# A change to a kernel

A Trainium2 kernel in raw Bass. Each change is traced through the code before it is run; then its result is given, and at the end why.

## The inputs

From the reference program:

~~~python
D_MODEL = 1024
BATCH = 1
SEQ = 512
DEPTH = 1
N_META = 16
ATT_HEADS = 8
ATT_HEAD_DIM = D_MODEL // 16
ATT_WIDTH = ATT_HEADS * ATT_HEAD_DIM
KV_LATENT = D_MODEL // 8
IDX_HEADS = 4
IDX_DIM = D_MODEL // 16
TOPK_MAX = 256
Q_BLOCK = 128
ML_HEADS = 4
ML_V_DIM = D_MODEL // 8
ML_QK_DIM = ML_V_DIM // 2
ML_WIDTH = ML_HEADS * ML_V_DIM
ML_CHUNK = 64
CONV_WIDTH = 4
GATE_SOFTCAP = 15.0
M_INIT = -1e30
D_FF = ((8 * D_MODEL // 3 + 255) // 256) * 256
LN_EPS = 1e-5
IN_SIZES = (ATT_WIDTH, KV_LATENT, IDX_HEADS * IDX_DIM, IDX_DIM, IDX_HEADS,
            2 * ML_HEADS * ML_QK_DIM, ML_WIDTH, ML_WIDTH, ML_HEADS, ML_HEADS)
D_IN = sum(IN_SIZES)
kernel_name = "hymba_dsa_mlstm_macaron_deepnorm"
_drawn_inputs = setup_inputs
def setup_inputs(seed: int = 0) -> dict:
    key = jax.random.key(seed)
    ks = jax.random.split(key, 24)
    beta = (8 * DEPTH) ** -0.25
    f32 = jnp.float32
    def nrm(k, shape, scale):
        return jax.random.normal(k, shape, f32) * scale
    return {
        "x": nrm(ks[0], (BATCH, SEQ, D_MODEL), 1.0),
        "meta_tokens": nrm(ks[1], (N_META, D_MODEL), 1.0),
        "ln1_g": 1.0 + nrm(ks[2], (DEPTH, D_MODEL), 0.02),
        "ln1_b": nrm(ks[3], (DEPTH, D_MODEL), 0.02),
        "ffn1_w_gate": nrm(ks[4], (DEPTH, D_MODEL, D_FF), D_MODEL ** -0.5),
        "ffn1_w_up": nrm(ks[5], (DEPTH, D_MODEL, D_FF), D_MODEL ** -0.5),
        "ffn1_w_down": nrm(ks[6], (DEPTH, D_FF, D_MODEL), D_FF ** -0.5 * beta),
        "w_in": nrm(ks[7], (DEPTH, D_MODEL, D_IN), D_MODEL ** -0.5),
        "w_uk": nrm(ks[8], (DEPTH, ATT_HEADS, ATT_HEAD_DIM, KV_LATENT), ATT_HEAD_DIM ** -0.5),
        "w_uv": nrm(ks[9], (DEPTH, ATT_HEADS, KV_LATENT, ATT_HEAD_DIM), KV_LATENT ** -0.5),
        "kv_norm_g": 1.0 + nrm(ks[10], (DEPTH, KV_LATENT), 0.02),
        "conv_w": nrm(ks[11], (DEPTH, CONV_WIDTH, 2 * ML_HEADS * ML_QK_DIM), CONV_WIDTH ** -0.5),
        "b_igate": nrm(ks[12], (DEPTH, ML_HEADS), 0.1),
        "b_fgate": jnp.linspace(3.0, 6.0, ML_HEADS, dtype=f32)[None, :] + nrm(ks[13], (DEPTH, ML_HEADS), 0.1),
        "ml_norm_g": 1.0 + nrm(ks[14], (DEPTH, ML_WIDTH), 0.02),
        "w_out": nrm(ks[15], (DEPTH, D_MODEL, D_MODEL), D_MODEL ** -0.5 * beta),
        "ln2_g": 1.0 + nrm(ks[16], (DEPTH, D_MODEL), 0.02),
        "ln2_b": nrm(ks[17], (DEPTH, D_MODEL), 0.02),
        "ffn2_w_gate": nrm(ks[18], (DEPTH, D_MODEL, D_FF), D_MODEL ** -0.5),
        "ffn2_w_up": nrm(ks[19], (DEPTH, D_MODEL, D_FF), D_MODEL ** -0.5),
        "ffn2_w_down": nrm(ks[20], (DEPTH, D_FF, D_MODEL), D_FF ** -0.5 * beta),
        "ln3_g": 1.0 + nrm(ks[21], (DEPTH, D_MODEL), 0.02),
        "ln3_b": nrm(ks[22], (DEPTH, D_MODEL), 0.02),
    }
def setup_inputs(seed=0):
    import zlib
    import numpy as np
    out = dict(_drawn_inputs(seed))
    spreads = {}
    factors = {'kv_norm_g': 8.0,
     'b_igate': 64.0,
     'ml_norm_g': 44.838,
     'ln2_g': 2.832,
     'ln2_b': 2.835,
     'ln3_g': 7.568,
     'ln3_b': 7.78}
    for name, (base, spread) in spreads.items():
        noise = np.random.default_rng([zlib.crc32(name.encode()), seed]).standard_normal(out[name].shape)
        drawn = base * np.exp(spread * noise) if base else spread * noise
        out[name] = __import__('jax').numpy.asarray(drawn.astype(out[name].dtype))
    for name, factor in factors.items():
        out[name] = (out[name] * factor).astype(out[name].dtype)
    return out
~~~

## The kernel

This version passes the check below. Parts that the changes do not touch are left out, as marked.

~~~python
from contextlib import ExitStack
import numpy as np
import concourse.bass as bass
from concourse import mybir
F32 = mybir.dt.float32
F32R = mybir.dt.float32r
ALU = mybir.AluOpType
ACT = mybir.ActivationFunctionType
AX = mybir.AxisListType
P = 128
D = 1024
KT = D // P
N_META = 16
SEQ = 512
T = N_META + SEQ
# ... lines 16 to 20 left out
TOPK = min(256, SEQ // 4)
ML_H, ML_DV = 4, 128
# ... lines 23 to 28 left out
K_SCALE = 64 ** -0.5
START = [0] + [N_META + P * j for j in range(4)]
ROWS = [N_META] + [P] * 4
NT = len(START)
END = [s + r for s, r in zip(START, ROWS)]
C_QA, C_CKV, C_QI, C_KI, C_WI = 0, 512, 640, 896, 960
C_QK, C_V, C_O, C_IF = 964, 1476, 1988, 2500
S_KI, S_WI, S_IF = 128, 192, 248
UW = 2048
# ... lines 38 to 40 left out
FFN_UNITS = FT + 2 * KT
MIX_UNITS = 14
UNIT0 = {0: 0, 2: FFN_UNITS + MIX_UNITS}
MIX0 = FFN_UNITS
# ... lines 45 to 50 stand in the diff
NV = V_CONV + CONV * 4
WARM_START, WARM_NORM = 10, 32
MASKED, TAKEN, UNPICKED = -2.0e38, -3.0e38, -1.0e30
def build(nc, a, out):
    ctx = ExitStack()
    with ctx:
        def sb(name, shape, dt=F32, scope=ctx):
            return scope.enter_context(nc.sbuf_tensor(name, shape, dt))
# ... lines 59 to 65 stand in the diff
        wraw = sb("wraw", [P, 2, UW])
        whi = sb("whi", [P, 2, UW], F32R)
        wlo = sb("wlo", [P, 2, UW], F32R)
        sil = sb("sil", [P, 2, T])
        ht = sb("ht", [P, 2, T])
        ident = sb("ident", [P, P])
# ... lines 72 to 95 left out
        with ExitStack() as s:
            qi = sb("qi", [P, 4, T], F32, s)
            qa = sb("qa", [P, 4, T], F32, s)
            ql = sb("ql", [P, ATT_H, T], F32, s)
            ct = sb("ct", [P, T], F32, s)
            cs = sb("cs", [P, NT, 256], F32, s)
            wuk = sb("wuk", [P, 4, LAT], F32, s)
# ... lines 103 to 109 stand in the diff
            kvg = sb("kvg", [P, LAT], F32, s)
            bg = sb("bg", [P, 8], F32, s)
# ... lines 112 to 118 stand in the diff
            nmax = sb("nmax", [P, NT, ATT_H], F32, s)
            rsum = sb("rsum", [P, NT, ATT_H], F32, s)
            rinv = sb("rinv", [P, NT, ATT_H], F32, s)
            bst = sb("bst", [P, ML_H * 4, 6], F32, s)
            mv = sb("mv", [P, ML_H * 4, 2], F32, s)
            mls = sb("mls", [P, 3, ML_H * 4], F32, s)
# ... lines 125 to 128 left out
        bst3 = sil[:, 0, 0:4 * KT * 6].rearrange("p (j n) -> p j n", j=4)
        mv3 = sil[:, 0, 192:200].rearrange("p (j n) -> p j n", j=4)
        sd3, rstd3 = sil[:, 0, 200:204], sil[:, 0, 204:208]
        SC_OFF = [None] + [sum(END[1:j]) for j in range(1, NT)]
        kit = qi[:, 2, :]
        wt_flat = ql[:, :, :].rearrange("p h t -> p (h t)")
# ... lines 135 to 151 stand in the diff
        yatt = qk_flat[:, 1024:1536]
        ig_row, lf_row = ht[0:4, 0, :], ht[0:4, 1, :]
        def yml(h):
            return (ht if h < 2 else rows)[:, h % 2, N_META:T]
        b_row, m_row = rows[0:4, 0, :], rows[0:4, 1, :]
# ... lines 157 to 171 left out
        w_lo = sem("w_lo")
        w_used = sem("w_used")
# ... lines 174 to 181 left out
        half_done = sem("half_done")
        proj_evac = sem("proj_evac")
        par_in = sem("par_in")
        pad_ready = sem("pad_ready")
# ... lines 186 to 191 left out
        dv = sem("dv")
# ... lines 193 to 206 left out
        tok_turned = sem("tok_turned")
        tok_ready = sem("tok_ready")
# ... lines 209 to 218 stand in the diff
        ml_var = sem("ml_var")
        ml_sd = sem("ml_sd")
# ... lines 221 to 272 left out
        def _(sp):
# ... lines 274 to 321 left out
            def mixer():
                for n in range(MIX_UNITS):
# ... lines 324 to 334 left out
                    if n < N_PROJ:
                        c0 = {0: C_QI, 2: C_QA, 3: C_QA + 256, 4: C_QK, 5: C_QK + 256, 6: C_V, 7: C_V + 256,
                              8: C_O, 9: C_O + 256}[n]
                        src = w_in[:, :, c0:c0 + 256]
                    else:
                        src = w_out[:, :, (n - N_PROJ) * 256:(n - N_PROJ + 1) * 256]
# ... lines 341 to 368 left out
        def _(pool):
            n_pl = [0]
            def link(ins):
                n_pl[0] += 1
                ins.then_inc(pl, 1)
                pool.wait_ge(pl, n_pl[0])
            def constants():
                link(pool.memset(ident[:, :], 0.0))
                pool.affine_select(out=ident[:, :], in_=ident[:, :], compare_op=ALU.not_equal, fill=1.0,
                                   base=0, pattern=[[-1, P]], channel_multiplier=1).then_inc(const_ready, 1)
# ... lines 379 to 383 left out
            def sums(p):
# ... lines 385 to 387 left out
                else:
                    pool.wait_ge(nm_spread, ML_H)
                    pool.wait_ge(tok_turned, 1)
                    pool.wait_ge(yml_lo, ML_H)
# ... lines 392 to 395 left out
                def add(m, sq_slot, n):
                    pool.wait_ge(s["z_done"], n)
                    pool.tensor_tensor(zs, zs, flat(x[:, m, :], p), ALU.add).then_inc(s["zsum_done"], 1)
                    pool.wait_ge(s["sq_done"], n)
                    pool.tensor_tensor(ss, ss, flat(sil[:, sq_slot, :], p), ALU.add).then_inc(s["sums_done"], 1)
# ... lines 401 to 413 left out
            def mix_lo(n):
                u = MIX0 + n
                pool.wait_ge(w_hi, u + 1)
                pool.tensor_tensor(wlo[:, u % 2, :], wraw[:, u % 2, :], whi[:, u % 2, :].bitcast(F32), ALU.subtract)\
                    .then_inc(w_lo, 1)
            def mixer():
                pool.wait_ge(w_used, FFN_UNITS)
                pool.memset(up[:, :, 0:CONV - 1], 0.0).then_inc(pad_ready, 1)
                link(pool.memset(sel, 0.0))
# ... lines 423 to 429 stand in the diff
                mix_lo(3)
                for j in range(1, NT):
                    pool.wait_ge(acc_done, 4 * j)
# ... lines 433 to 460 stand in the diff
            sums(0)
            mixer()
            sums(1)
            mix_lo(MIX_UNITS + 1)
            norm_lo(1)
            for i, q in enumerate(POOL_HALVES):
# ... lines 467 to 469 left out
                pool.tensor_tensor(half_row(zrow, q), half_row(zrow, q), gb[:, 1, 512:1024], ALU.add).then_inc(out_pool, 1)
        @block.scalar
        def _(act):
            n_ac = [0]
            def link(ins):
                n_ac[0] += 1
                ins.then_inc(ac, 1)
                act.wait_ge(ac, n_ac[0])
            def hi(u, s, width, late, first=False):
                act.wait_ge(raw_in[s], landed(u, s, late))
                if not first:
                    act.wait_ge(w_used, u - 1)
                act.activation(whi[:, s, 0:width], wraw[:, s, 0:width], ACT.Copy).then_inc(w_hi, 1)
            def input_hi():
                for k in range(KT):
                    if k == 1:
                        act.wait_ge(gate0_in, 16)
                        act.activation(whi[:, 0, 0:HALF_W], wraw[:, 0, 0:HALF_W], ACT.Copy).then_inc(gate0_hi, 1)
                    if k == KT // 2:
                        act.wait_ge(raw_in[0], 32)
                        act.activation(whi[:, 0, HALF_W:UW], wraw[:, 0, HALF_W:UW], ACT.Copy).then_inc(w_hi, 1)
# ... lines 491 to 493 left out
                    act.activation(xh[:, k, :], x[:, k, :], ACT.Copy).then_inc(xin_hi, 1)
# ... lines 495 to 558 left out
            def proj_out(n, src, dst, func=ACT.Copy):
                filled(act, n)
                act.activation(dst, src, func).then_inc(proj_evac, 1)
            def mixer():
# ... lines 563 to 565 left out
                for n, (j0, j1) in ((2, (0, 4)), (3, (4, 5))):
                    filled(act, n)
                    src = ps[:, 0:2, :] if n == 2 else ps[:, 2, 0:256]
                    dst = cs[:, j0:j1, :].rearrange("p j n -> p (j n)")
                    act.activation(halves(dst) if n == 2 else dst, src, ACT.Copy).then_inc(proj_evac, 1)
# ... lines 571 to 573 left out
                for c in range(2):
# ... lines 575 to 577 left out
                    act.activation(kit[r, END[3]:T], ps[r, 5 + 2 * c, 0:P], ACT.Copy).then_inc(ki_ready, 1)
                proj_out(4, ps[:, 0, :], qa[:, 0, N_META:T])
                for k in range(4 * (NT - 1)):
# ... lines 581 to 584 left out
                    src = keys(ROWS[j], END[j], 4 + 2 * (k % 2))
                    dst = like_keys(sil[0:ROWS[j], k % 2, 0:END[j]], END[j])
                    act.activation(dst, src, ACT.Relu).then_inc(relu_done, 1)
# ... lines 588 to 591 left out
                proj_out(5, ps[:, 2, :], qa[:, 1, N_META:T])
                act.wait_ge(ct_turned, 1)
                act.activation(ct[:, 0:END[3]], ps[:, 4, 0:END[3]], ACT.Copy)
                act.activation(ct[:, END[3]:T], ps[:, 5, 0:P], ACT.Copy).then_inc(ct_ready, 1)
                hi(MIX0 + 4, 0, UW, False)
                for c in range(2):
# ... lines 598 to 644 stand in the diff
                        act.activation(mls[:, 0, :], mls[:, 0, :], ACT.Sqrt).then_inc(ml_sd, 1)
                    act.wait_ge(ql_done, h + 1)
                    act.activation(ql[:, h, N_META:T], ps[:, 4 + h % 4, :], ACT.Copy).then_inc(ql_ready, 1)
# ... lines 648 to 653 left out
            def mlstm_hi(h):
                act.wait_ge(yml_ready, h + 1)
                act.activation(xh[:, 4 + h, N_META:T], yml(h), ACT.Copy).then_inc(yml_hi, 1)
            def attention():
                def exps(G, qs):
                    j, g = 1 + G // 2, G % 2
                    n = END[j]
                    for q in qs:
                        k = 4 * G + q
                        h = 4 * g + q
                        act.wait_ge(nmax_ready, k + 1)
                        if q == 0 and G >= 2:
                            act.wait_ge(pt_turned, TP0[G - 1])
                        if q == 0 and G == 1:
                            act.wait_ge(hn_turned, ML_H)
                        act.activation(pbuf[G % 2][:, q, 0:n], sil[:, k % 2, 0:n], ACT.Exp,
                                       bias=nmax[:, j, h:h + 1], scale=ATT_SCALE,
                                       accum_out=rsum[:, j, h:h + 1]).then_inc(p_ready, 1)
# ... lines 672 to 721 left out
        def _(pe):
            def split_product(s, col, k, b, first, last, data, p=0, passes=(0, 1, 2)):
                w_h, w_l = whi[:, s, col:col + P], wlo[:, s, col:col + P]
                a_h, a_l = data
                for n, (w, v) in enumerate(((w_h, a_h), (w_l, a_h), (w_h, a_l))):
                    if n in passes:
                        for e, width, mov in moving(v[:, k, :], p):
                            mm = pe.matmul(ps[:, b + e, 0:width], w, mov, start=(first and n == 0), stop=(last and n == 2))
                return mm
            X = (xh, xl)
# ... lines 732 to 832 left out
            def by_feature(n, use, mc, p=0):
                u = MIX0 + n
                for k in range(KT):
                    mm = split_product(u % 2, k * 256 + mc * P, k, 2 * (use % 2), k == 0, k == KT - 1, X, p)
                mm.then_inc(w_used if use % 2 else half_done, 1)
# ... lines 838 to 844 left out
            def bank_pair_free(use):
                if use >= 2:
                    pe.wait_ge(proj_evac, use - 1)
            def unit(n, p=0):
                pe.wait_ge(w_lo, MIX0 + n + 1)
                for c in range(2):
                    bank_pair_free(2 * n + c)
                    by_feature(n, 2 * n + c, c, p)
# ... lines 853 to 863 left out
            def mixer():
# ... lines 865 to 880 left out
                for c in range(2):
                    for j in range(NT):
                        b, o = (4 + 2 * c, START[j]) if j < 4 else (5 + 2 * c, 0)
                        c0 = S_KI - 64 * c
# ... lines 885 to 891 left out
                for k in range(4 * (NT - 1)):
                    j, h = 1 + k // 4, k % 4
                    r0, n = 64 * (h % 2), END[j]
# ... lines 895 to 905 left out
                mm.then_inc(w_used, 1)
                pe.wait_ge(w_lo, MIX0 + 4)
# ... lines 908 to 916 left out
                def turn_rows(src, b):
                    for j in range(NT):
                        dst = ps[0:4, b, START[j]:END[j]] if j < 4 else ps[0:4, b + 1, 0:P]
                        mm = pe.transpose(dst, src[0:ROWS[j], j, 0:4], ident[0:ROWS[j], 0:ROWS[j]])
                    mm.then_inc(row_turned, 1)
                turn_rows(gate, 6)
                pe.wait_ge(ct_ready, 1)
                turn_rows(gate2, 4)
# ... lines 925 to 950 stand in the diff
                        if (n, c) > (N_PROJ + 1, 0):
                            out_product(n, c, MLSTM_K, True)
                        if (n, c) == (N_PROJ, 0):
# ... lines 954 to 956 left out
            def out_product(n, c, ks, first):
                m = 2 * (n - N_PROJ) + c
                s = (MIX0 + n) % 2
                if first:
                    pe.wait_ge(w_lo, MIX0 + n + 1)
                    if m >= 4:
                        pe.wait_ge(F[1]["z_done"], m - 3)
                for k in ks:
# ... lines 965 to 1017 stand in the diff
                        mm = pe.transpose(ps[:, h, j * P:(j + 1) * P], nums[:, h, j, 0:ML_DV], ident[:, :])
                    mm.then_inc(hn_turned, 1)
            def attention():
                def scores(k):
                    j, h = 1 + k // ATT_H, k % ATT_H
                    n = END[j]
                    if k < 3:
                        pe.wait_ge(ql_ready, (5, 7, ATT_H)[k])
                    if k >= 2:
                        pe.wait_ge(s_masked, k - 1)
                    parts = 1 if n <= 512 else 2
                    w = n // parts
                    for e in range(parts):
                        mm = pe.matmul(ps[:, 4 + 2 * (k % 2) + e, 0:w], ql[:, h, START[j]:END[j]],
                                       ct[:, e * w:(e + 1) * w], start=True, stop=True)
                    mm.then_inc(s_done, 1)
# ... lines 1034 to 1105 left out
        def _(dve):
            n_dv = [0]
            def link(ins):
                n_dv[0] += 1
                ins.then_inc(dv, 1)
                dve.wait_ge(dv, n_dv[0])
# ... lines 1112 to 1193 left out
            def norm_rows():
                dve.wait_ge(bst3_done, 4 * KT)
                for j in range(4):
                    ins = dve.bn_aggr(mv3[:, j, :], bst3[:, j, :])
# ... lines 1198 to 1239 left out
            def index_scores():
# ... lines 1241 to 1253 left out
                dve.tensor_tensor(cmat, cmat, kvg[:, :].unsqueeze(1).broadcast_to([P, NT, LAT]), ALU.mult).then_inc(c_ready, 1)
                for k in range(4 * (NT - 1)):
# ... lines 1256 to 1258 left out
                    src = sil[:, k % 2, 0:END[j]]
                    if h == 0:
                        dve.tensor_scalar(dst, src, wi[:, j, 0:1], None, ALU.mult).then_inc(acc_done, 1)
                    else:
                        dve.wait_ge(acc_done, k)
                        dve.scalar_tensor_tensor(dst, src, wi[:, j, h:h + 1], dst, ALU.mult, ALU.add).then_inc(acc_done, 1)
            def select(j, r0=0, r1=TOPK // 8):
                w = sc[:, SC_OFF[j]:SC_OFF[j] + END[j]]
                dve.wait_ge(idx_masked, j)
                for r in range(r0, r1):
                    link(dve.max(top8[:, r % 2, :], w))
                    link(dve.match_replace(w, top8[:, r % 2, :], w, TAKEN))
                if r1 == TOPK // 8:
                    dve.tensor_scalar(w, w, (MASKED + TAKEN) / 2, UNPICKED, ALU.is_gt, ALU.mult).then_inc(bias_ready, 1)
            def gate_rows():
                link(dve.memset(m_row, 0.0))
                def fetch(row, b, c):
                    dve.tensor_scalar(row[:, 0:END[3]], ps[0:4, b, 0:END[3]], c, None, ALU.mult)
                    return dve.tensor_scalar(row[:, END[3]:T], ps[0:4, b + 1, 0:P], c, None, ALU.mult)
                dve.wait_ge(row_turned, 1)
                link(fetch(ig_row, 6, SOFTCAP))
                dve.wait_ge(row_turned, 2)
                link(fetch(lf_row, 4, -1.0))
                link(dve.tensor_tensor_scan(b_row, lf_row, m_row, 0.0, ALU.add, ALU.add))
# ... lines 1283 to 1288 stand in the diff
                    dve.wait_ge(proj_evac, 8 + c + 1)
                    for t in range(CONV):
                        tap = vec[:, V_CONV + 4 * t + c:V_CONV + 4 * t + c + 1]
                        src = up[:, c, t:t + T]
                        if t == 0:
                            ins = dve.tensor_scalar(qk[:, c, :], src, tap, None, ALU.mult)
                        else:
                            ins = dve.scalar_tensor_tensor(qk[:, c, :], src, tap, qk[:, c, :], ALU.mult, ALU.add)
                        if t < CONV - 1:
                            link(ins)
# ... lines 1299 to 1340 stand in the diff
                den = nums[:, :, :, ML_DV]
                link(dve.scalar_tensor_tensor(hj(mls[:, 0, :]), den, -1.0, den, ALU.mult, ALU.max))
                link(dve.tensor_tensor(hj(mls[:, 0, :]), hj(mls[:, 0, :]), em, ALU.max))
                link(dve.reciprocal(mls[:, 1, :], mls[:, 0, :]))
                link(dve.tensor_tensor(mls[:, 0, :], mls[:, 1, :], mls[:, 1, :], ALU.mult))
                link(dve.tensor_tensor(mls[:, 0, :], mls[:, 0, :], mv[:, :, 1], ALU.mult))
                dve.tensor_scalar(mls[:, 0, :], mls[:, 0, :], EPS, None, ALU.add).then_inc(ml_var, 1)
# ... lines 1348 to 1350 left out
                for h in range(ML_H):
                    for j in range(4):
                        q = h * 4 + j
                        v = nums[:, h, j, 0:ML_DV]
                        ins = dve.tensor_scalar(v, v, mv[:, q, 0:1], mls[:, 2, q:q + 1], ALU.subtract, ALU.mult)
                    ins.then_inc(hn_ready, 1)
# ... lines 1357 to 1362 left out
            def attention():
# ... lines 1364 to 1377 left out
                def normalise(j):
# ... lines 1379 to 1383 left out
                    dve.tensor_tensor(yatt.rearrange("p (h d) -> p h d", h=ATT_H),
                                      ps[:, 2, :].rearrange("p (h d) -> p h d", h=ATT_H),
                                      rinv[:, j, :].unsqueeze(2).broadcast_to([P, ATT_H, ATT_D]), ALU.mult).then_inc(y_ready, 1)
                def att_lo(j):
                    dve.wait_ge(ya_hi, j)
                    dve.tensor_tensor(xl[:, 0:4, START[j]:END[j]], ps[:, 2, :].rearrange("p (c r) -> p c r", c=4),
                                      xh[:, 0:4, START[j]:END[j]].bitcast(F32), ALU.subtract).then_inc(ya_lo, 1)
                late = None
                def copy_even(G, tiles):
                    for i in tiles:
                        t = TP0[G] + i
                        if t % 2 == 0:
# ... lines 1396 to 1398 left out
                            dve.tensor_copy(pt_flat[0:ROWS[i], 0:512], ps[0:ROWS[i], 0, :]).then_inc(pt_even, 1)
                for G in range(GROUPS + 1):
# ... lines 1401 to 1412 left out
                    if G >= 1:
                        copy_even(G - 1, range(2, last_tile + 1))
# ... lines 1415 to 1420 stand in the diff
            ffn(0)
# ... lines 1422 to 1436 stand in the diff
                residual(1, m, 4 + m % 4, 1.0 / ALPHA)
                if m in LATE_UNITS:
                    lo(MIX0 + LATE_UNITS[m], LATE_UNITS[m] % 2, UW)
# ... lines 1440 to 1458 left out
~~~

## The check

Each version is built for the chip and then run in the instruction-level simulator with its race detector on. The run must end, and the outputs must be finite and agree with the reference within bounds. A version can fail by a data race, a semaphore race, a deadlock, NaN or inf, wrong values, a read of memory that it has not written, or a refusal by the build. The simulator fills memory that was never written with NaN and refuses most reads of bytes that still belong to an earlier tile.

## Change 1, to the kernel above

~~~diff
--- before.py
+++ after.py
@@ -45,6 +45,7 @@
 N_PROJ = 10
 LATE_UNITS = {1: 12, 3: 13, 5: 14}
 GROUPS = 2 * (NT - 1)
+VW = ML_DV + 2
 V_G = [0, 16]
 V_B = [8, 24]
 V_MLG, V_CONV = 32, 36
@@ -59,7 +60,6 @@
         def sem(name):
             return ctx.enter_context(nc.semaphore(name))
         ps = ctx.enter_context(nc.psum_tensor("ps", [P, 8, 512], F32))
-        ST_BANKS = [[(0, 0)], [(1, 0)], [(2, 0)], [(3, 0), (4, T - START[3])]]
         def pair(b):
             return ps[:, b:b + 2, 0:HT]
         x = sb("x", [P, KT, T])
@@ -103,7 +103,7 @@
             wuv = sb("wuv", [P, ATT_H, ATT_D], F32, s)
             qk = sb("qk", [P, 4, T], F32, s)
             upad = sb("upad", [P, 4 * (T + CONV - 1)], F32, s)
-            v1 = sb("v1", [P, NT, ML_H, ML_DV + 1], F32, s)
+            v1 = sb("v1", [P, NT, ML_H, VW], F32, s)
             sg = sb("sg", [P, 4, T], F32, s)
             sc = sb("sc", [P, sum(END[1:])], F32, s)
             rows = sb("rows", [P, 2, T], F32, s)
@@ -112,7 +112,7 @@
             wi = sb("wi", [P, NT, IDX_H], F32, s)
             gate = sb("gate", [P, NT, 8], F32, s)
             gate2 = sb("gate2", [P, NT, 4], F32, s)
-            tok = sb("tok", [P, NT, 8], F32, s)
+            tok = sb("tok", [P, NT, 12], F32, s)
             top8 = sb("top8", [P, 2, 8], F32, s)
             crms = sb("crms", [P, 2, NT], F32, s)
             smax = sb("smax", [P, NT, ATT_H], F32, s)
@@ -135,17 +135,19 @@
         TP0 = [0]
         for G in range(GROUPS):
             TP0.append(TP0[-1] + G // 2 + 2)
-        QS = [max(s_, N_META) for s_ in START]
-        WT_OFF = [sum(T - QS[k] for k in range(i)) for i in range(NT)]
-        WT_W = sum(T - s_ for s_ in QS)
-        def wt(h, i, c0, c1):
-            o = (0, WT_W, 0, 0)[h] + WT_OFF[i] - QS[i]
-            return (qi_flat if h == 2 else wt_flat)[0:ROWS[i], o + c0:o + c1]
-        sel = wt_flat[:, 2 * WT_W:2 * WT_W + 4 * P]
+        sel = wt_flat[:, 0:4 * P]
+        selp = wt_flat[:, 4 * P:6 * P]
+        esp = wt_flat[:, 6 * P:6 * P + 2 * SEQ].rearrange("p (c q) -> p c q", c=2)
+        qs = wt_flat[:, 6 * P + 2 * SEQ:6 * P + 4 * SEQ].rearrange("p (c q) -> p c q", c=2)
+        st = wt_flat[:, 6 * P + 4 * SEQ:6 * P + 4 * SEQ + 8 * VW].rearrange("p (j c v) -> p j c v", j=4, c=2)
+        qi_flat = qi[:, :, :].rearrange("p c t -> p (c t)")
+        wts = qi_flat[:, 0:4 * SEQ].rearrange("p (j g q) -> p j g q", j=4, g=ML_H)
+        place = (0, 2, 1, 3)
+        kw = sil[:, :, :].rearrange("p e t -> p (e t)")[:, 0:1024].rearrange("p (i f) -> p i f", i=4)
+        e_arg, k_arg = sil[0:4, 0, :], sil[0:4, 1, :]
         up = upad[:, :].rearrange("p (c t) -> p c t", c=4)
-        nums = upad[:, 0:ML_H * 4 * (ML_DV + 1)].rearrange("p (h j v) -> p h j v", h=ML_H, j=4)
+        nums = upad[:, 0:ML_H * 4 * VW].rearrange("p (h j v) -> p h j v", h=ML_H, j=4)
         pbuf = [qi[:, :, :], upad[:, 0:4 * T].rearrange("p (h t) -> p h t", h=4)]
-        qi_flat = qi[:, :, :].rearrange("p c t -> p (c t)")
         pt_flat = v1[:, :, :, :].rearrange("p j h v -> p (j h v)")
         qk_flat = qk[:, :, :].rearrange("p c t -> p (c t)")
         olt = [qk_flat[:, g * 512:(g + 1) * 512] for g in range(2)]
@@ -209,10 +211,17 @@
         conv_done = sem("conv_done")
         qk_ready = sem("qk_ready")
         nm_spread = sem("nm_spread")
+        esp_spread = sem("esp_spread")
+        esp_ready = sem("esp_ready")
+        qs_ready = sem("qs_ready")
+        kt_turned = sem("kt_turned")
+        kw_ready = sem("kw_ready")
+        inc_done = sem("inc_done")
+        st_ready = sem("st_ready")
+        wt_ready = sem("wt_ready")
         arg_done = sem("arg_done")
         exp_done = sem("exp_done")
-        st_done = sem("st_done")
-        st_used = sem("st_used")
+        s_turned = sem("s_turned")
         wt_masked = sem("wt_masked")
         num_done = sem("num_done")
         num_copied = sem("num_copied")
@@ -423,7 +432,12 @@
                 pool.affine_select(out=sel.rearrange("p (h n) -> p h n", h=4), in_=sel.rearrange("p (h n) -> p h n", h=4),
                                    compare_op=ALU.not_equal, fill=1.0, base=0, pattern=[[-1, 4], [0, P]],
                                    channel_multiplier=1).then_inc(pad_ready, 1)
-                pool.memset(v1[:, :, :, ML_DV:ML_DV + 1], 1.0).then_inc(pad_ready, 1)
+                link(pool.memset(selp, 0.0))
+                pool.affine_select(out=selp.rearrange("p (c e n) -> p c e n", c=2, e=2),
+                                   in_=selp.rearrange("p (c e n) -> p c e n", c=2, e=2),
+                                   compare_op=ALU.not_equal, fill=1.0, base=0, pattern=[[-2, 2], [-1, 2], [0, 64]],
+                                   channel_multiplier=1).then_inc(pad_ready, 1)
+                pool.memset(v1[:, :, :, ML_DV:VW], 1.0).then_inc(pad_ready, 1)
                 mix_lo(1)
                 norm_lo(0)
                 mix_lo(2)
@@ -433,28 +447,36 @@
                     d = sc[:, SC_OFF[j] + START[j]:SC_OFF[j] + END[j]]
                     pool.affine_select(out=d, in_=d, compare_op=ALU.is_ge, fill=MASKED, base=0,
                                        pattern=[[-1, P]], channel_multiplier=1).then_inc(idx_masked, 1)
-                for n in range(4, N_PROJ + 1):
-                    mix_lo(n)
                 def causal_mask(j):
                     pool.wait_ge(bias_ready, j)
                     d = sc[:, SC_OFF[j] + START[j]:SC_OFF[j] + END[j]]
                     pool.affine_select(out=d, in_=d, compare_op=ALU.is_ge, fill=UNPICKED, base=0,
                                        pattern=[[-1, P]], channel_multiplier=1).then_inc(mask_ready, 1)
-                for j in range(1, NT - 1):
-                    causal_mask(j)
+                def decay_mask(h):
+                    pool.wait_ge(exp_done, h + 1)
+                    d = wts[:, :, place[h], :]
+                    pool.affine_select(out=d, in_=d, compare_op=ALU.is_ge, fill=0.0, base=0,
+                                       pattern=[[0, 4], [1, P]], channel_multiplier=-1).then_inc(wt_masked, 1)
+                for n in (4, 5, 6):
+                    mix_lo(n)
+                causal_mask(1)
+                mix_lo(7)
+                decay_mask(0)
+                decay_mask(1)
+                causal_mask(2)
+                mix_lo(8)
+                decay_mask(2)
+                decay_mask(3)
+                mix_lo(9)
+                causal_mask(3)
+                mix_lo(N_PROJ)
                 mix_lo(N_PROJ + 1)
-                for h in range(ML_H):
-                    for i in range(1, NT):
-                        pool.wait_ge(st_used, 4 * h + min(i, 3) + 1)
-                        d = wt(h, i, START[i], END[i])
-                        pool.affine_select(out=d, in_=d, compare_op=ALU.is_ge, fill=0.0, base=0,
-                                           pattern=[[1, ROWS[i]]], channel_multiplier=-1).then_inc(wt_masked, 1)
-                causal_mask(NT - 1)
                 for h in range(ML_H):
                     pool.wait_ge(yml_hi, h + 1)
                     pool.tensor_tensor(xl[:, 4 + h, N_META:T], yml(h), xh[:, 4 + h, N_META:T].bitcast(F32),
                                        ALU.subtract)\
                         .then_inc(yml_lo, 1)
+                causal_mask(NT - 1)
             constants()
             for k in range(KT):
                 x_lo(k, xin_hi, k + 1, x_split, 0)
@@ -598,47 +620,62 @@
                     proj_out(6 + c, ps[:, 2 * c, :], qa[:, 2 + c, N_META:T])
                 hi(MIX0 + 5, 1, UW, True)
                 act.wait_ge(pad_ready, 1)
-                for n in (4, 5):
+                def qk_out(n):
                     for c in range(2):
                         proj_out(2 * n + c, pair(2 * c), halves(up[:, 2 * (n - 4) + c, CONV - 1:CONV - 1 + T]))
                     hi(MIX0 + n + 2, n % 2, UW, True)
-                act.wait_ge(tok_turned, 1)
-                tt = ps[:, 6, 0:NT * 8].rearrange("p (j e) -> p j e", e=8)
-                act.activation(tok[:, :, 0:4], tt[:, :, 0:4], ACT.Copy)
-                act.activation(tok[:, :, 4:8], tt[:, :, 4:8], ACT.Exp).then_inc(tok_ready, 1)
-                for n in (6, 7):
+                def v_out(n, part):
                     h0 = 2 * (n - 6)
-                    proj_out(2 * n, ps[:, 0:2, :].rearrange("p b (j h v) -> p (b j) h v", j=2, h=2),
-                             v1[:, 0:4, h0:h0 + 2, 0:ML_DV])
-                    proj_out(2 * n + 1, ps[:, 2, 0:256].rearrange("p (h v) -> p h v", h=2),
-                             v1[:, 4, h0:h0 + 2, 0:ML_DV])
-                    hi(MIX0 + n + 2, n % 2, UW, True)
-                for c in range(4):
+                    if part == 0:
+                        proj_out(2 * n, ps[:, 0:2, :].rearrange("p b (j h v) -> p (b j) h v", j=2, h=2),
+                                 v1[:, 0:4, h0:h0 + 2, 0:ML_DV])
+                    else:
+                        proj_out(2 * n + 1, ps[:, 2, 0:256].rearrange("p (h v) -> p h v", h=2),
+                                 v1[:, 4, h0:h0 + 2, 0:ML_DV])
+                        hi(MIX0 + n + 2, n % 2, UW, True)
+                def o_out(use):
+                    proj_out(use, ps[:, 2 * (use % 2), :], sg[:, use - 16, N_META:T], ACT.Sigmoid)
+                def silu_qk(c):
                     act.wait_ge(conv_done, c + 1)
                     act.activation(qk[:, c, :], qk[:, c, :], ACT.Silu).then_inc(qk_ready, 1)
                 def exps(h):
-                    for i in range(NT):
-                        act.wait_ge(arg_done, 5 * h + i + 1)
-                        w = wt(h, i, QS[i], T)
-                        act.activation(w, w, ACT.Exp).then_inc(exp_done, 1)
-                for n in (8, 9):
-                    for c in range(2):
-                        proj_out(2 * n + c, ps[:, 2 * c, :], sg[:, 2 * (n - 8) + c, N_META:T], ACT.Sigmoid)
-                    hi(MIX0 + n + 2, n % 2, UW, True)
-                    if n == 8:
-                        exps(0)
-                        exps(1)
+                    act.wait_ge(arg_done, 4 * (h + 1))
+                    act.activation(wts[:, :, place[h], :], wts[:, :, place[h], :], ACT.Exp).then_inc(exp_done, 1)
+                def copy_num(j):
+                    for c, b in ((0, 4), (1, 7)):
+                        act.wait_ge(num_done, 2 * (j - 1) + c + 1)
+                        act.activation(nums[:, c::2, j - 1, :], ps[:, b, 0:2 * VW].rearrange("p (h v) -> p h v", h=2),
+                                       ACT.Copy).then_inc(num_copied, 1)
+                qk_out(4)
+                act.wait_ge(tok_turned, 1)
+                tt = ps[:, 6, 0:NT * 12].rearrange("p (j e) -> p j e", e=12)
+                act.activation(tok[:, :, 0:4], tt[:, :, 0:4], ACT.Copy)
+                act.activation(tok[:, :, 4:12], tt[:, :, 4:12], ACT.Exp).then_inc(tok_ready, 1)
+                for c, b in ((0, 4), (1, 7)):
+                    act.wait_ge(esp_spread, c + 1)
+                    act.activation(esp[:, c, :], ps[:, b, :], ACT.Exp).then_inc(esp_ready, 1)
+                qk_out(5)
+                exps(0)
+                exps(1)
+                for c in range(3):
+                    silu_qk(c)
+                v_out(6, 0)
+                silu_qk(3)
+                v_out(6, 1)
                 exps(2)
-                def copy_num(h):
-                    for c, b in ((0, 4), (1, 7)):
-                        act.wait_ge(num_done, 2 * h + c + 1)
-                        act.activation(nums[:, h, 2 * c:2 * c + 2, :],
-                                       ps[:, b, 0:2 * (ML_DV + 1)].rearrange("p (j v) -> p j v", j=2),
-                                       ACT.Copy).then_inc(num_copied, 1)
-                copy_num(0)
                 exps(3)
-                for h in range(1, ML_H):
-                    copy_num(h)
+                v_out(7, 0)
+                v_out(7, 1)
+                o_out(16)
+                o_out(17)
+                hi(MIX0 + 10, 0, UW, True)
+                copy_num(1)
+                copy_num(2)
+                o_out(18)
+                copy_num(3)
+                o_out(19)
+                hi(MIX0 + 11, 1, UW, True)
+                copy_num(4)
                 for h in range(ATT_H):
                     if h == 2:
                         act.wait_ge(ml_var, 1)
@@ -925,26 +962,39 @@
                 bank_pair_free(7)
                 by_feature(3, 7, 1, 1)
                 unit(4)
-                unit(5)
                 pe.wait_ge(row_ready, 1)
                 for j in range(NT):
-                    for c, src in ((0, ig_row), (4, b_row)):
-                        mm = pe.transpose(ps[:, 6, 8 * j + c:8 * j + c + 4], src[:, START[j]:START[j] + P], ident[0:4, 0:4])
+                    for c, src in ((0, ig_row), (4, b_row), (8, k_arg)):
+                        mm = pe.transpose(ps[:, 6, 12 * j + c:12 * j + c + 4], src[:, START[j]:START[j] + P], ident[0:4, 0:4])
                 mm.then_inc(tok_turned, 1)
+                pe.wait_ge(pad_ready, 4)
+                for c, b in ((0, 4), (1, 7)):
+                    pe.matmul(ps[:, b, :], selp[0:4, c * P:(c + 1) * P], e_arg[:, N_META:T], start=True, stop=True)\
+                        .then_inc(esp_spread, 1)
+                spread(0)
+                unit(5)
+                pe.wait_ge(tok_ready, 1)
+                spread(1)
                 unit_v(6)
+                turn_keys()
+                spread(2)
+                spread(3)
                 unit_v(7)
-                pe.wait_ge(pad_ready, 3)
-                pe.wait_ge(tok_ready, 1)
-                spread(0)
-                spread(1)
-                unit(8, 1)
-                pe.wait_ge(w_lo, MIX0 + 10)
-                bank_pair_free(18)
-                by_feature(9, 18, 0, 1)
-                spread(2)
-                bank_pair_free(19)
-                by_feature(9, 19, 1, 1)
-                mlstm()
+                state_steps()
+                o_half(16)
+                scores(1)
+                o_half(17)
+                scores(2)
+                numerators(1)
+                o_half(18, 0, 4)
+                scores(3)
+                numerators(2)
+                o_half(18, 4, KT)
+                scores(4)
+                numerators(3)
+                o_half(19)
+                numerators(4)
+                lat_queries()
                 attention()
                 for n in range(N_PROJ, MIX_UNITS):
                     for c in range(2):
@@ -965,53 +1015,81 @@
                     mm = split_product(s, k * 256 + c * P, k, 4 + m % 4, first and k == ks[0], not first and k == ks[-1], X, 1)
                 if not first:
                     mm.then_inc(w_used if c else half_done, 1)
+            def o_half(use, k0=0, k1=KT):
+                n, c = 8 + (use - 16) // 2, use % 2
+                if k0 == 0:
+                    pe.wait_ge(w_lo, MIX0 + n + 1)
+                    bank_pair_free(use)
+                for k in range(k0, k1):
+                    mm = split_product((MIX0 + n) % 2, k * 256 + c * P, k, 2 * c, k == 0, k == KT - 1, X, 1)
+                if k1 == KT:
+                    mm.then_inc(w_used if c else half_done, 1)
             def spread(h):
                 if h >= 2:
-                    pe.wait_ge(arg_done, 5 * (h - 1))
+                    pe.wait_ge(arg_done, 4 * (h - 1))
                 pe.matmul(ps[:, 5 + h % 2, :], sel[0:4, h * P:(h + 1) * P], lf_row[:, N_META:T], start=True, stop=True)\
                     .then_inc(nm_spread, 1)
-            def mlstm():
-                def scores(h):
+            def turn_keys():
+                pe.wait_ge(esp_ready, 2)
+                pe.wait_ge(qk_ready, 4)
+                for i in range(4):
+                    for c in range(2):
+                        o = (i % 2) * 256 + c * P
+                        mm = pe.transpose(ps[0:ROWS[i], 4 + 3 * (i // 2), o:o + P], qk[:, 2 + c, START[i]:END[i]], ident[:, :])
+                    if i % 2:
+                        mm.then_inc(kt_turned, 1)
+            def step_at(i, c):
+                return (4 + 3 * c, i * VW) if i < 3 else (3, c * VW)
+            def state_steps():
+                pe.wait_ge(kw_ready, 4)
+                pe.wait_ge(proj_evac, 16)
+                for i in range(4):
+                    for h in range(ML_H):
+                        b, o = step_at(i, h // 2)
+                        r0 = 64 * (h % 2)
+                        mm = pe.matmul(ps[r0:r0 + 64, b, o:o + VW], kw[0:ROWS[i], i, h * 64:(h + 1) * 64],
+                                       v1[0:ROWS[i], i, h, :], start=True, stop=True)
+                    mm.then_inc(inc_done, 1)
+            def scores(j):
+                if j == 1:
+                    pe.wait_ge(arg_done, 16)
+                else:
+                    pe.wait_ge(wt_ready, j - 1)
+                for h in range(ML_H):
                     r0 = 64 * (h % 2)
-                    for b, parts in enumerate(ST_BANKS):
-                        if h >= 1:
-                            pe.wait_ge(st_used, 4 * (h - 1) + b + 1)
-                        for i, o in parts:
-                            mm = pe.matmul(ps[0:ROWS[i], b, o:o + T - QS[i]], qk[r0:r0 + 64, 2 + h // 2, START[i]:END[i]],
-                                           qk[r0:r0 + 64, h // 2, QS[i]:T], start=True, stop=True)
-                        mm.then_inc(st_done, 1)
-                def numerators(h):
-                    pe.wait_ge(wt_masked, 4 * (h + 1))
-                    for c, b in ((0, 4), (1, 7)):
-                        if h >= 1:
-                            pe.wait_ge(num_copied, 2 * h - 1 + c)
-                        for q in range(2):
-                            j = 1 + 2 * c + q
-                            for i in range(j + 1):
-                                mm = pe.matmul(ps[:, b, q * (ML_DV + 1):(q + 1) * (ML_DV + 1)],
-                                               wt(h, i, START[j], END[j]), v1[0:ROWS[i], i, h, :],
-                                               start=(i == 0), stop=(i == j))
-                        mm.then_inc(num_done, 1)
-                spread(3)
-                pe.wait_ge(proj_evac, 2 * N_PROJ)
-                pe.wait_ge(qk_ready, 4)
-                for h in range(ML_H):
-                    scores(h)
-                    if h >= 1:
-                        numerators(h - 1)
-                numerators(ML_H - 1)
-                pe.wait_ge(arg_done, 5 * ML_H)
+                    mm = pe.matmul(ps[:, 5 + h % 2, (h // 2) * P:(h // 2 + 1) * P], qk[r0:r0 + 64, 2 + h // 2, START[j]:END[j]],
+                                   qk[r0:r0 + 64, h // 2, START[j]:END[j]], start=True, stop=True)
+                mm.then_inc(s_turned, 1)
+            def numerators(j):
+                pe.wait_ge(wt_ready, j)
+                if j == 1:
+                    pe.wait_ge(st_ready, 1)
+                    pe.wait_ge(qs_ready, 2)
+                for p in range(2):
+                    for h in (2 * p, 2 * p + 1):
+                        if j > 1 and p == 0:
+                            pe.wait_ge(num_copied, 2 * (j - 1) - 1 + h)
+                        pe.matmul(ps[:, 4 + 3 * (h % 2), p * VW:(p + 1) * VW], wts[:, j - 1, place[h], :], v1[:, j, h, :],
+                                  start=True, stop=False)
+                    for h in (2 * p, 2 * p + 1):
+                        r0 = 64 * (h % 2)
+                        mm = pe.matmul(ps[:, 4 + 3 * (h % 2), p * VW:(p + 1) * VW], qs[r0:r0 + 64, p, (j - 1) * P:j * P],
+                                       st[r0:r0 + 64, j - 1, p, :], start=False, stop=True)
+                        if p == 1:
+                            mm.then_inc(num_done, 1)
+            def lat_queries():
+                pe.wait_ge(wt_ready, 4)
                 pe.wait_ge(par_in, 16 * 5)
                 for h in range(ATT_H):
                     r0 = 64 * (h % 2)
                     if h in (0, 3):
-                        pe.wait_ge(num_copied, 2 * ML_H - (h == 0))
+                        pe.wait_ge(num_copied, 8 - (h == 0))
                     if h >= 4:
                         pe.wait_ge(ql_ready, h - 3)
                     pe.matmul(ps[:, 4 + h % 4, :], wuk[r0:r0 + 64, h // 2, :], qa[r0:r0 + 64, h // 2, N_META:T],
                               start=True, stop=True).then_inc(ql_done, 1)
             def turn_mlstm():
-                pe.wait_ge(st_used, 4 * ML_H)
+                pe.wait_ge(proj_evac, 2 * N_PROJ)
                 for h in range(ML_H):
                     pe.wait_ge(hn_ready, h + 1)
                     for j in range(4):
@@ -1283,6 +1361,12 @@
                 link(dve.tensor_tensor(ig_row, ig_row, b_row, ALU.subtract))
                 link(dve.tensor_tensor_scan(m_row, ig_row, ig_row, -1.0e30, ALU.max, ALU.max))
                 link(dve.tensor_scalar(lf_row, m_row, -1.0, None, ALU.mult))
+                for j in range(1, NT):
+                    dve.tensor_scalar(e_arg[:, START[j]:END[j]], lf_row[:, START[j]:END[j]], m_row[:, START[j] - 1:START[j]],
+                                      None, ALU.add)
+                for j in range(NT):
+                    dve.tensor_scalar(k_arg[:, START[j]:END[j]], ig_row[:, START[j]:END[j]], lf_row[:, END[j] - 1:END[j]],
+                                      None, ALU.add)
                 dve.scalar_tensor_tensor(b_row, b_row, -1.0, m_row, ALU.mult, ALU.subtract).then_inc(row_ready, 1)
             def convolve():
                 for c in range(4):
@@ -1299,42 +1383,55 @@
                     ins.then_inc(conv_done, 1)
             def arguments(h):
                 dve.wait_ge(nm_spread, h + 1)
-                if h == 3:
-                    dve.wait_ge(num_done, 2)
-                for i in range(NT):
+                for j in range(1, NT):
+                    dve.tensor_scalar(wts[:, j - 1, place[h], :], ps[:, 5 + h % 2, (j - 1) * P:j * P], tok[:, j, h:h + 1],
+                                      0.0, ALU.add, ALU.min).then_inc(arg_done, 1)
+            def decayed_queries():
+                dve.wait_ge(esp_ready, 2)
+                for c in range(2):
+                    dve.wait_ge(qk_ready, c + 1)
+                    dve.tensor_tensor(qs[:, c, :], qk[:, c, N_META:T], esp[:, c, :], ALU.mult).then_inc(qs_ready, 1)
+            def decayed_keys():
+                for i in range(4):
                     R = ROWS[i]
-                    dve.tensor_scalar(wt(h, i, QS[i], T), ps[0:R, 5 + h % 2, QS[i] - N_META:SEQ], tok[0:R, i, h:h + 1],
-                                      0.0, ALU.add, ALU.min).then_inc(arg_done, 1)
+                    dve.wait_ge(kt_turned, 1 + i // 2)
+                    kt = ps[0:R, 4 + 3 * (i // 2), (i % 2) * 256:(i % 2 + 1) * 256]
+                    dve.scalar_tensor_tensor(kw[0:R, i, :].rearrange("p (h d) -> p h d", h=ML_H),
+                                             kt.rearrange("p (h d) -> p h d", h=ML_H), K_SCALE,
+                                             tok[0:R, i, 8:12].unsqueeze(2).broadcast_to([R, ML_H, 64]),
+                                             ALU.mult, ALU.mult).then_inc(kw_ready, 1)
+            def states():
+                dve.wait_ge(inc_done, 4)
+                for c in range(2):
+                    link(dve.tensor_copy(st[:, 0, c, :], ps[:, 4 + 3 * c, 0:VW]))
+                for j in range(1, 4):
+                    for c in range(2):
+                        b, o = (4 + 3 * c, j * VW) if j < 3 else (3, c * VW)
+                        e = END[j] - 1 - N_META
+                        ins = dve.scalar_tensor_tensor(st[:, j, c, :], st[:, j - 1, c, :], esp[:, c, e:e + 1],
+                                                       ps[:, b, o:o + VW], ALU.mult, ALU.add)
+                        if j < 3:
+                            link(ins)
+                ins.then_inc(st_ready, 1)
             def mlstm():
-                def weights(h):
-                    for b, parts in enumerate(ST_BANKS):
-                        dve.wait_ge(st_done, 4 * h + b + 1)
-                        dve.wait_ge(exp_done, 5 * h + (1, 2, 3, 5)[b])
-                        for i, o in parts:
-                            w = wt(h, i, QS[i], T)
-                            ins = dve.scalar_tensor_tensor(w, ps[0:ROWS[i], b, o:o + T - QS[i]], K_SCALE, w, ALU.mult, ALU.mult)
-                        ins.then_inc(st_used, 1)
-                def head_stats(h):
-                    for j in range(4):
-                        if j in (0, 2):
-                            dve.wait_ge(num_copied, 2 * h + 1 + j // 2)
+                def weights(j):
+                    dve.wait_ge(s_turned, j)
+                    if j == 1:
+                        dve.wait_ge(wt_masked, ML_H)
+                    d = wts[:, j - 1, :, :].rearrange("p (b c) q -> p b (c q)", b=2)
+                    dve.scalar_tensor_tensor(d, ps[:, 5:7, 0:2 * P], K_SCALE, d, ALU.mult, ALU.mult).then_inc(wt_ready, 1)
+                for j in range(1, NT):
+                    weights(j)
+                    select(4, 2 * (j - 1), 2 * j)
+                for j in range(4):
+                    dve.wait_ge(num_copied, 2 * (j + 1))
+                    for h in range(ML_H):
                         dve.bn_stats(bst[:, h * 4 + j, :], nums[:, h, j, 0:ML_DV]).then_inc(dv, 1)
                         n_dv[0] += 1
-                    dve.wait_ge(dv, n_dv[0])
-                    for q in range(4 * h, 4 * h + 4):
-                        dve.bn_aggr(mv[:, q, :], bst[:, q, :]).then_inc(dv, 1)
-                        n_dv[0] += 1
-                weights(0)
-                weights(1)
-                arguments(2)
-                select(4, 12, TOPK // 8)
-                weights(2)
-                arguments(3)
-                head_stats(0)
-                head_stats(1)
-                weights(3)
-                head_stats(2)
-                head_stats(3)
+                dve.wait_ge(dv, n_dv[0])
+                for q in range(4 * ML_H):
+                    dve.bn_aggr(mv[:, q, :], bst[:, q, :]).then_inc(dv, 1)
+                    n_dv[0] += 1
                 dve.wait_ge(dv, n_dv[0])
                 hj = lambda v: v.rearrange("p (h j) -> p h j", h=ML_H)
                 em = tok[:, :, :].rearrange("p j e -> p e j")[:, 4:8, 1:NT]
@@ -1415,6 +1512,8 @@
                         if late is not None:
                             att_lo(late)
                         late = last_tile if (G - 1) % 2 else None
+                    if G < 4:
+                        select(4, 8 + 2 * G, 10 + 2 * G)
                 normalise(late)
                 att_lo(late)
             inputs()
@@ -1422,15 +1521,18 @@
             norm(0)
             index_scores()
             select(1)
+            gate_rows()
             select(2)
-            gate_rows()
-            select(3)
-            convolve()
-            select(4, 0, 8)
             dve.wait_ge(tok_ready, 1)
             arguments(0)
             arguments(1)
-            select(4, 8, 12)
+            convolve()
+            decayed_queries()
+            decayed_keys()
+            arguments(2)
+            arguments(3)
+            select(3)
+            states()
             mlstm()
             attention()
             for m in range(KT):
~~~

### Trace

Step 1, the hunks in order.
- VW = 130 is added, and ST_BANKS goes.
- v1 rows widen to 130, and tok rows to 12.
- sel moves to ql columns 0:512. selp, esp, qs and st follow in ql; wts lies in qi, kw/e_arg/k_arg in sil, nums in upad.
- New semaphores replace st_done and st_used.
- Pool gains selp, `decay_mask`, a new mix_lo order and a later causal_mask(4).
- ACT's mixer is reordered, with esp, whole-head exps and copy_num(j).
- PE gains esp spreads (banks 4, 7), turn_keys (4, 7), state_steps (4, 7, 3), o_half (0, 2), scores (5, 6) and numerators (4, 7).
- DVE gains e_arg, k_arg, decayed queries/keys, states, a new weights, and select(4) spread over mlstm and attention.

Step 2, extents. ql holds 8·528 = 4224 floats. st starts at 768+2048 = 2816 and takes 8·130 = 1040, ending at 3856, so it fits. wts takes 2048 of 2112, kw 1024 of 1056, and nums 16·130 = 2080 of 4·531 = 2124. SBUF grows by 80+80 bytes; the total cannot be formed from the printed lines.

Step 3, row arithmetic. With lf_row = -m, e_arg in chunk j is m[START[j]-1] - m[t], and k_arg in chunk i is ig-b minus m[END[i]-1]. Both are at most 0 because m is a running maximum, so no exp overflows. `link` closes m_row, ig_row and lf_row before use. Does any transposed column of k_arg lack a write? Five loop trips cover 0:528; the last transpose reads 400:528. e_arg is read only from 16. sil's earlier readers are the index scores, which come after the relu_done chain and before gate_rows in DVE's own stream; the `link` waits in gate_rows cover them before e_arg and k_arg are written. PE waits row_ready, attached to the last instruction of DVE's FIFO stream.

Step 4, early banks. fetch reads 6/7 and 4/5 before row_ready. PE then puts tok in bank 6 (60 columns), esp in 4 and 7, and spread(0) in 5. spread(1) overwrites bank 6 only after `pe.wait_ge(tok_ready, 1)`. pad_ready reaches 4: up, sel, selp, v1. That covers sel, selp and the ones columns. The selp condition channel-2c-e gives head 2c+e on partitions 64e onward, matching qk's layout.

Step 5, keys. turn_keys waits esp_ready 2, so banks 4 and 7 have been read. kt_turned rises after i=1 (bank 4) and i=3 (bank 7), and DVE's wait `1 + i // 2` matches. kw overwrites e_arg and k_arg: their PE reads lead to esp_ready and tok_ready, both already waited on by DVE. decayed_keys has one PSUM input and one SBUF input, which is legal.

Step 6, states. state_steps waits kw_ready 4 and proj_evac 16. Is bank 3 free? Its last tenant is unit 5's pair, and count 16 includes that evacuation. Offsets 0, 130, 260 end at 390 in banks 4/7, and i=3 ends at 260 in bank 3. Every group is a single start/stop matmul, so clearing bits cannot harm neighbouring data. states links each step for j<3. esp at END[j]-1-16 is the whole chunk's decay, and st[j-1] is the state entering chunk j. For j=1 that is the 16 meta tokens, for j=4 all of chunks 0 to 3.

Step 7, weights. place puts heads 0,2 in slots 0,1 and 1,3 in slots 2,3. scores writes bank 5+h%2 at (h//2)·128. The view `p (b c) q -> p b (c q)` pairs bank 5 with heads 0,2 and bank 6 with 1,3. The Trainium skill's PSUM page forbids different row tiles in one bank at once; here each bank receives only one row half. scores(1) waits arg_done 16, and later ones wt_ready j-1, so banks 5/6 are read first. The mask keeps q-p>=0, i.e. key not after query.

Step 8, numerators. Could the p=1 start wipe a partial sum of p=0? By the same page first_mm clears the bank's bits, but both p=0 heads have had their stop=True matmul before p=1 begins; data stay. The state matmul uses row half 64·(h%2) and its own bank per half. At j=2 the waits are num_copied 1 (bank 4) and 2 (bank 7), matching copy_num's two increments; at j=4 they are 5 and 6. num_done rises at h=2 and h=3, when banks 4 and 7 are complete. `nums[:, c::2, j-1, :]` receives heads c and c+2 in bank order.

Step 9, o_half(18) is split across scores(3) and numerators(2). Its open group is in bank 2; the others use 4 to 7. It is undisturbed. Uses 16/18 increment half_done and 17/19 w_used, as by_feature did.

Step 10, is there a cycle? ACT reaches exps(2) needing nm_spread 3; PE gives it after turn_keys, which needs silu_qk(3). That ACT issues after v_out(6,0), which needs only unit_v(6)'s first use, issued before turn_keys. Pool's mix_lo(7) needs qk_out(5); causal_mask(2) needs select(2). mix_lo(8) needs v_out(6,1). decay_mask(3) needs exps(3), which is ahead of v_out(7). mix_lo(9) needs v_out(7,1); of Pool's steps, unit_v(7) needs only mix_lo(7). causal_mask(3) needs select(3), which precedes states. hi(10) waits for unit 8, finished by o_half(17) before numerators(1). copy_num(2) precedes o_out(18), and numerators(2) precedes the second half of o_half(18). copy_num(3) precedes o_out(19), with o_half(19) after numerators(3). No cycle appears.

Step 11, the late reuse of buffers. lat_queries waits wt_ready 4, num_copied 7 for bank 4 and 8 for bank 7. ql writes follow ql_done, issued after every read of sel, qs and st on PE; esp's DVE reads precede st_ready. turn_mlstm waits proj_evac 20 for banks 0 and 2; bank 3's DVE reads precede hn_ready. exps over wts follow s_done and nmax_ready, after numerators(4).

Step 12, select(4). Ranges 0:8 in mlstm and 8:16 for G=0..3 give TOPK//8 = 16 once each, with the last setting bias_ready 4. Tile 4 is first used at G=6. causal_mask(4) now follows yml_lo, so it depends on mlstm_hi; where ACT calls mlstm_hi, and where mask_ready is waited on, are left out. A cycle would need mlstm_hi to sit after group 6; nothing printed shows that.

Step 13, weighing. No printed line yields a fault. The riskiest access is the numerators' two groups per bank in 4 and 7, closed by `start=False, stop=True` for both heads before p=1 starts and by the num_copied waits. The leftover doubt is the hidden attention order and hidden references to removed names. The forecast is a pass.

Verdict before the run: it passes the check (chance of passing: 82 in 100).

### Result

The version passed the check. It also gave the right result on a Trainium2 chip.

## Why change 1 passed

A near version was refused by the build:

~~~text
AssertionError: scalar_tensor_tensor: in0 lowers to [[4096, 128], [128, 2], [512, 2], [1, 128]], which has 3 free dimensions of more than one element; the compiler back end takes at most two besides the partition dimension (contiguous dimensions merge: slice or rearrange the operand so that they do, or issue one scalar_tensor_tensor per outer index) (the compiler back end: "ScalarTensorTensor instruction requires 2D or 3D inputs")
  line 1182, in build: @block.vector
  line 1535, in _: mlstm()
  line 1423, in mlstm: weights(j)
  line 1420, in weights: dve.scalar_tensor_tensor(d, ps[:, 5:7, 0:2 * P].rearrange("p b (c q) -> p c b q", c=2), K_SCALE, d,
~~~

From that version to this one (the hunks that bear on the fault; one other is left out):

~~~diff
--- before.py
+++ after.py
@@ -142,5 +142,6 @@
         st = wt_flat[:, 6 * P + 4 * SEQ:6 * P + 4 * SEQ + 8 * VW].rearrange("p (j c v) -> p j c v", j=4, c=2)
         qi_flat = qi[:, :, :].rearrange("p c t -> p (c t)")
-        wts = qi_flat[:, 0:4 * SEQ].rearrange("p (h j q) -> p h j q", h=ML_H, j=4)
+        wts = qi_flat[:, 0:4 * SEQ].rearrange("p (j g q) -> p j g q", j=4, g=ML_H)
+        place = (0, 2, 1, 3)
         kw = sil[:, :, :].rearrange("p e t -> p (e t)")[:, 0:1024].rearrange("p (i f) -> p i f", i=4)
         e_arg, k_arg = sil[0:4, 0, :], sil[0:4, 1, :]
@@ -454,5 +455,5 @@
                 def decay_mask(h):
                     pool.wait_ge(exp_done, h + 1)
-                    d = wts[:, h, :, :]
+                    d = wts[:, :, place[h], :]
                     pool.affine_select(out=d, in_=d, compare_op=ALU.is_ge, fill=0.0, base=0,
                                        pattern=[[0, 4], [1, P]], channel_multiplier=-1).then_inc(wt_masked, 1)
@@ -640,5 +641,5 @@
                 def exps(h):
                     act.wait_ge(arg_done, 4 * (h + 1))
-                    act.activation(wts[:, h, :, :], wts[:, h, :, :], ACT.Exp).then_inc(exp_done, 1)
+                    act.activation(wts[:, :, place[h], :], wts[:, :, place[h], :], ACT.Exp).then_inc(exp_done, 1)
                 def copy_num(j):
                     for c, b in ((0, 4), (1, 7)):
@@ -1069,5 +1070,5 @@
                         if j > 1 and p == 0:
                             pe.wait_ge(num_copied, 2 * (j - 1) - 1 + h)
-                        pe.matmul(ps[:, 4 + 3 * (h % 2), p * VW:(p + 1) * VW], wts[:, h, j - 1, :], v1[:, j, h, :],
+                        pe.matmul(ps[:, 4 + 3 * (h % 2), p * VW:(p + 1) * VW], wts[:, j - 1, place[h], :], v1[:, j, h, :],
                                   start=True, stop=False)
                     for h in (2 * p, 2 * p + 1):
@@ -1384,5 +1385,5 @@
                 dve.wait_ge(nm_spread, h + 1)
                 for j in range(1, NT):
-                    dve.tensor_scalar(wts[:, h, j - 1, :], ps[:, 5 + h % 2, (j - 1) * P:j * P], tok[:, j, h:h + 1],
+                    dve.tensor_scalar(wts[:, j - 1, place[h], :], ps[:, 5 + h % 2, (j - 1) * P:j * P], tok[:, j, h:h + 1],
                                       0.0, ALU.add, ALU.min).then_inc(arg_done, 1)
             def decayed_queries():
@@ -1417,7 +1419,6 @@
                     if j == 1:
                         dve.wait_ge(wt_masked, ML_H)
-                    d = wts[:, :, j - 1, :].rearrange("p (c b) q -> p c b q", c=2)
-                    dve.scalar_tensor_tensor(d, ps[:, 5:7, 0:2 * P].rearrange("p b (c q) -> p c b q", c=2), K_SCALE, d,
-                                             ALU.mult, ALU.mult).then_inc(wt_ready, 1)
+                    d = wts[:, j - 1, :, :].rearrange("p (b c) q -> p b (c q)", b=2)
+                    dve.scalar_tensor_tensor(d, ps[:, 5:7, 0:2 * P], K_SCALE, d, ALU.mult, ALU.mult).then_inc(wt_ready, 1)
                 for j in range(1, NT):
                     weights(j)
~~~

The tightest place is the operand shape of the multiply in `weights(j)`. The message gives the rule: `scalar_tensor_tensor` takes at most two free dimensions besides the partition dimension, after contiguous ones merge.

The near version kept `wts` head-major and viewed banks 5 and 6 as `"p b (c q) -> p c b q"`. The message shows the result, [128, 2], [512, 2], [1, 128]: three free dimensions that cannot merge, since the head pair steps 128 inside a bank while the bank steps 512. Its `d` was written with three free dimensions too, with steps 1024, 512 and 1, but the first two merge into [512, 4], so `d` stayed within the limit; the PSUM operand is the one that the message names.

This version keeps PSUM in its own order: `ps[:, 5:7, 0:2 * P]` is [512, 2], [1, 256]. SBUF is permuted instead. `wts` becomes `(j g q)`, and `place = (0, 2, 1, 3)` puts heads 0 and 2 in slots 0 and 1 (bank 5) and heads 1 and 3 in slots 2 and 3 (bank 6). `d` is then 512 contiguous elements. The values stay right because `arguments`, `exps`, `decay_mask` and `numerators` all index `place[h]`.

The simulator run and the chip run both passed. One other hunk between the two versions is left out, so what it changed is not shown.

The trace in hindsight. Step 7 decided it on meaning: it matched slots to banks, but did not count the free dimensions of the new `scalar_tensor_tensor`, the point on which the near version was refused.

Step 9 is false: "Its open group is in bank 2". `o_half` writes bank `2 * c` with `c = use % 2`; for use 18 that is bank 0. The conclusion survives, because bank 0 too lies outside 4 to 7.

Step 10's "unit_v(7) needs only mix_lo(7)" rests on left-out lines, since the body of `unit_v` is not printed. Step 12's hidden order of `mlstm_hi` and `mask_ready` was rightly left open. The pass settles that no deadlock arises there and that no hidden use of a removed name broke the build.

To carry over. When a change fuses several heads or PSUM banks into one `scalar_tensor_tensor`, write out each operand's free dimensions after merging and count at most two. If the layout is permuted to achieve that, check that every writer and reader uses the same slot map.
